# A change to a kernel

A Trainium2 kernel in Tile. Each change is traced through the code before it is run; then its result is given, and at the end why.

## The inputs

From the reference program:

~~~python
D_MODEL = 1024
BATCH = 1
SEQ = 1024
DEPTH = 1
MLA_HEADS = 8
QK_NOPE = 64
QK_ROPE = 32
V_HEAD = 64
Q_LORA = 256
KV_LORA = 128
ROPE_THETA = 10000.0
Q_BLOCK = 128
MLA_WIDTH = MLA_HEADS * V_HEAD
RWKV_HEADS = 8
RWKV_HEAD = 64
RWKV_WIDTH = RWKV_HEADS * RWKV_HEAD
DECAY_LORA = 64
A_LORA = 64
GATE_LORA = 128
GN_EPS = 64e-5
N_BRANCHES = 2
MIX_WIDTH = MLA_WIDTH + RWKV_WIDTH
FFN_HIDDEN = 2816
CONV_WIDTH = 3
NORM_EPS = 1e-6
MLA_COLS = Q_LORA + KV_LORA + QK_ROPE
RWKV_COLS = 3 * RWKV_WIDTH + A_LORA + 2 * DECAY_LORA + 2 * GATE_LORA
GATE_COLS = N_BRANCHES * D_MODEL
IN_COLS = MLA_COLS + RWKV_COLS + GATE_COLS
kernel_name = "hybrid_mla_rwkv7_gated_encoder"
~~~

The reference program's inputs, by name, type and shape:

~~~text
x: float32 [1, 1024, 1024]
positions: int32 [1, 1024]
norm_mix_g: float32 [1, 1024]
w_in: float32 [1, 1024, 4448]
b_gate: float32 [1, 2, 1024]
q_a_norm_g: float32 [1, 256]
kv_a_norm_g: float32 [1, 128]
w_uq: float32 [1, 256, 768]
w_ukv: float32 [1, 128, 1024]
qn_norm_g: float32 [1, 64]
qr_norm_g: float32 [1, 32]
kn_norm_g: float32 [1, 64]
kr_norm_g: float32 [1, 32]
shift_mu: float32 [1, 2, 1984]
w0: float32 [1, 2, 512]
w2: float32 [1, 2, 64, 512]
a0: float32 [1, 512]
a2: float32 [1, 64, 512]
g2: float32 [1, 2, 128, 512]
k_k: float32 [1, 512]
k_a: float32 [1, 512]
r_k: float32 [1, 8, 64]
ln_x_g: float32 [1, 512]
ln_x_b: float32 [1, 512]
w_o: float32 [1, 1024, 1024]
w_merge: float32 [1, 1024, 1024]
norm_ffn_g: float32 [1, 1024]
w_ffn_gate: float32 [1, 1024, 2816]
w_ffn_up: float32 [1, 1024, 2816]
ffn_conv_w: float32 [1, 3, 2816]
ffn_conv_b: float32 [1, 2816]
w_ffn_down: float32 [1, 2816, 1024]
~~~

## The kernel

This version passes the check below. Parts that the changes do not touch are left out, as marked.

~~~python
import math
from contextlib import ExitStack
import numpy as np
import concourse.bass as bass
import concourse.tile as tile
from concourse import mybir
from concourse._compat import with_exitstack
F32 = mybir.dt.float32
R = mybir.dt.float32r
I32 = mybir.dt.int32
AF = mybir.ActivationFunctionType
ALU = mybir.AluOpType
# ... lines 13 to 15 left out
D = 1024
T = 1024
FFN = 2816
NF = FFN // 128
NCH = 16
C = 64
NPAIR = 4
DECAY = math.exp(-0.5)
GN_EPS = 64e-5
EPS = 1e-6
GROUPS = ((0, 6), (6, 12), (12, 17), (17, 22))
C_ID, C_B64, C_ONE, C_CTR, C_B16, C_MF, C_TI = 0, 128, 256, 384, 512, 640, 768
C_FREQ = 1280
C_EPS = 1281
C_GNE = 1282
C_KKB = 1283
NCONST = 1284
# ... lines 33 to 38 stand in the diff
LAG = 4
PROLOGUE = {
    0: ((0, 0, "a0", 9), (0, 0, "a1", 9)), 6: ((0, 0, None, 2),), 7: ((0, 0, None, 2),), 8: ((0, 0, "inv", 9), (0, 1, "b0", 9)),
    10: ((0, 1, "b1", 9),), **{k: ((0, 1, None, 1),) for k in range(14, 20)}, 20: ((0, 1, "sb", 9),), 26: ((0, 0, "u", 9),),
    **{k: ((0, 1, None, 1),) for k in range(28, 32)}, 33: ((1, 0, "a0", 9),),
    38: ((0, 0, "y", 9),), 41: ((0, 0, "t", 9), (1, 0, "a1", 9),),
    **{k: ((1, 0, None, 1),) for k in range(48, 52)}, 52: ((1, 0, "inv", 9),), 60: ((1, 1, "b0", 9),),
}
SLOT = {
    0: ((1, 1, "b1", 9),), **{k: ((1, 1, None, 1),) for k in range(3, 9)}, 9: ((1, 1, "sb", 9),),
    **{k: ((1, 1, None, 1),) for k in range(11, 15)},
    13: ((1, 1, None, 1), (2, 0, "a0", 9), (1, 0, "u", 9)),
    14: ((1, 1, None, 1), (2, 0, "a1", 9),), 15: ((1, 0, "y", 9),), 17: ((1, 0, "t", 9),),
# ... lines 52 to 56 left out
VSPEC = (
    ("gmix", 8), ("bgate", 16), ("mp", 16), ("mn", 16), ("gqa", 2), ("gkva", 1), ("gqn", 1), ("gkn", 1),
    ("gq1", 1), ("gq2", 1), ("gkr", 1), ("w0f", 4), ("w0b", 4), ("a0", 4), ("kk", 4), ("ka", 4), ("rk", 4),
# ... lines 60 to 67 left out
T_CQ, T_CKV, T_L1, T_L2, T_GF, T_GB, T_RKV, T_GATE = 0, 2, 3, 4, 5, 6, 7, 19
NT_IN = 35
@with_exitstack
def block_kernel(ctx: ExitStack, tc: tile.TileContext, a):
    nc = tc.nc
    V, S, G = nc.vector, nc.scalar, nc.gpsimd
    mult, add, sub = ALU.mult, ALU.add, ALU.subtract
    H = (slice(0, 64), slice(64, 128))
    NOSYNC = mybir.DependencyInfo(mybir.DependencyClass.NoSync, mybir.DependencyReason.DATA)
    def pool(name, bufs=1, side="left", space=bass.MemoryType.SB):
        return tc.tile_pool(name=name, bufs=bufs, side=side, space=space, reuse_waits="tile")
    def psum(name, bufs=1, side="left"):
        return tc.tile_pool(name=name, bufs=bufs, side=side, space=PSUM, reuse_waits="tile")
# ... lines 81 to 85 left out
    def act(out, in_, func, **kw):
        name = SETS.get(func)
        if name is None:
            return S.activation(out, in_, func, **kw)
        if name != cur["set"]:
            ld = S.preload_act_table_set(name)
            for g in cur["group"]:
                tc.add_manual_dep(ld.ins, g.ins.name, NOSYNC, reason="table set order")
            if cur["load"] is not None and not cur["group"]:
                tc.add_manual_dep(ld.ins, cur["load"].ins.name, NOSYNC, reason="table set order")
            cur.update(set=name, load=ld, group=[])
        i = S.activation(out, in_, func, **kw)
        tc.add_manual_dep(i.ins, cur["load"].ins.name, NOSYNC, reason="table set order")
        cur["group"].append(i)
        return i
    cst = cp.tile([128, NCONST], F32, name="cst")
    nc.sync.dma_start(cst, a["consts"])
    vec = cp.tile([128, NVEC], F32, name="vec")
    nc.sync.dma_start(vec, a["vecs"])
    ident = cst[:, C_ID:C_ID + 128]
    b64 = cst[:, C_B64:C_B64 + 128]
    ones = cst[:, C_ONE:C_ONE + 128]
    ctr = cst[:, C_CTR:C_CTR + 128]
    b16 = cst[:, C_B16:C_B16 + 128]
    eps = cst[:, C_EPS:C_EPS + 1]
    gneps = cst[:, C_GNE:C_GNE + 1]
    kkb = cst[:, C_KKB:C_KKB + 1]
    def vc(name, i=0, rows=slice(0, 128)):
        o = VOFF[name] + i
        return vec[rows, o:o + 1]
    def dt(name, shape):
        return dr.tile(shape, F32, name=name)
    d_gate = [dt(f"d_gate{j}", [128, T]) for j in range(16)]
    d_gl = [dt(f"d_gl{d}", [128, T]) for d in range(2)]
    d_rw = {q: [dt(f"d_{q}{p}", [128, T]) for p in range(NPAIR)]
            for q in ("r", "v", "kk", "x1", "x2", "s0", "s1", "bo")}
    d_qh = [dt(f"d_qh{h}", [96, T]) for h in range(8)]
    d_ql = [dt(f"d_ql{h}", [96, T]) for h in range(8)]
    d_kh = [dt(f"d_kh{h}", [64, T]) for h in range(8)]
    d_kl = [dt(f"d_kl{h}", [64, T]) for h in range(8)]
    d_krh = dt("d_krh", [32, T])
    d_krl = dt("d_krl", [32, T])
    d_vh = dt("d_vh", [4, 128, 8, 128])
    d_vl = dt("d_vl", [4, 128, 8, 128])
    d_oa = [dt(f"d_oa{p}", [128, T]) for p in range(NPAIR)]
    d_ob = [dt(f"d_ob{p}", [128, T]) for p in range(NPAIR)]
    def halves(n=T):
        return [slice(i, i + 512) for i in range(0, n, 512)]
    def split(x, hi, lo, eng=None):
        S.copy(hi, x)
# ... lines 136 to 146 stand in the diff
        n = len(xs)
        for k, (xh, xl) in enumerate(xs):
            ws = slice(k * 128, (k + 1) * 128)
            for hs in halves():
                nc.tensor.matmul(ps[:, hs], wh[:, ws], xh[:, hs], start=(first and k == 0), stop=False)
                nc.tensor.matmul(ps[:, hs], wh[:, ws], xl[:, hs], start=False, stop=False)
            for hs in halves():
                nc.tensor.matmul(ps[:, hs], wl[:, ws], xh[:, hs], start=False, stop=(last and k == n - 1))
    def mm32(ps, w, x, first=True, last=True):
        for hs in halves():
            nc.tensor.matmul(ps[:, hs], w, x[:, hs], start=first, stop=last)
    def rsqrt_(out, ss, scale, bias):
        act(out, ss, AF.Ln, scale=scale, bias=bias)
        act(out, out, AF.Exp, scale=-0.5)
    scb_ = ExitStack()
    cbp = scb_.enter_context(pool("cbp"))
    smask = cbp.tile([128, 512], F32, name="smask")
    G.memset(smask, 1.0)
    G.memset(smask.rearrange("p (c t) -> p c t", t=C)[:, :, 0:1], 0.0)
# ... lines 166 to 200 stand in the diff
    V.tensor_scalar(c0, c0, -1.0, 1.0, op0=mult, op1=add)
    ka1 = ap_.tile([128, 4], F32, name="ka1")
    oka = VOFF["ka"]
    V.tensor_scalar(ka1, vec[:, oka:oka + 4], -1.0, 1.0, op0=mult, op1=add)
# ... lines 205 to 235 stand in the diff
        V.tensor_scalar(ang, ang, cst[:, C_FREQ:C_FREQ + 1], None, op0=mult)
        magic = 12582912.0
        for dst, off, fin in ((sinT, 0.0, 0.0), (cosT, 0.25, 0.5 * math.pi)):
            kq = tt("kq")
            V.tensor_scalar(kq, ang, 1.0 / (2 * math.pi), off, op0=mult, op1=add)
            V.tensor_scalar(kq, kq, magic, -magic, op0=add, op1=add)
            src = ang
            rest = 2 * math.pi
            for bits in (8, 8, 8, 24):
                if bits == 24:
                    cc = float(np.float32(rest))
                else:
                    m, e = math.frexp(rest)
                    cc = math.ldexp(math.floor(m * 2 ** bits), e - bits)
                rest -= cc
                V.scalar_tensor_tensor(out=dst, in0=kq, scalar=-cc, in1=src, op0=mult, op1=add)
                src = dst
            pi_ = 3.1415925
            if fin:
                V.tensor_scalar(dst, dst, fin, pi_, op0=add, op1=ALU.min)
                V.tensor_scalar(dst, dst, -pi_, None, op0=ALU.max)
# ... lines 257 to 458 stand in the diff
    wk = sb.enter_context(pool("wk"))
    def v3(t):
        return t.rearrange("p (c t) -> p c t", t=C)
    def scb():
# ... lines 463 to 469 stand in the diff
    state = {}
    def half(src):
        t = wk.tile([128, 512], F32, tag="ld", name="ld", bufs=4)
        nc.sync.dma_start(t, src)
        return t
    def dirs(d, t):
        return v3(t if d == 0 else t[:, ::-1])
    def prep_a(p, w, n, q):
        hts = (HT[w], HT[1 - w])
        Pp = wk.tile([128, NCH, C + 1], F32, tag="Pp", name="Pp")
        iP = wk.tile([128, NCH, C], F32, tag="iP", name="iP")
        pin, pex, last = Pp[:, :, 1:65], Pp[:, :, 0:64], Pp[:, :, 64:65]
        G.memset(Pp[:, :, 0:1], 1.0)
        for d in range(2):
            sg = half(d_rw[f"s{d}"][p][:, hts[d]])
            t = sg if d == 0 else sg[:, ::-1]
            V.tensor_tensor_scan(t, smask, t, 0.0, mult, add)
            act(pin[:, DS[d]], dirs(d, sg), AF.Exp, scale=-DECAY)
            act(iP[:, DS[d]], dirs(d, sg), AF.Exp, scale=DECAY)
        pcs = wk.tile([128, NCH], F32, tag="pcs", name="pcs", bufs=3)
        V.tensor_copy(pcs[:, :, None], last)
        q.update(pin=pin, pcs=pcs)
        yield "a0", 0
        BK = wk.tile([128, NCH, 128], F32, tag="BK", name="BK")
        AXk = wk.tile([128, NCH, C], F32, tag="AXk", name="AXk")
        for key, eng, dst, f in (("x1", G, BK[:, :, 0:64], iP), ("kk", V, AXk, pex), ("x2", G, BK[:, :, 64:128], iP)):
            for d in range(2):
                eng.tensor_tensor(out=dst[:, DS[d]], in0=dirs(d, half(d_rw[key][p][:, hts[d]])), in1=f[:, DS[d]], op=mult)
        q.update(BK=BK, AXk=AXk)
        yield "a1", 0
        NM = wk.tile([128, NCH, C], F32, tag="NM", name="NM")
        for c0_ in (0, 8):
            ps = scb()
            p3 = ps.rearrange("p (c t) -> p c t", t=C)
            for c in range(8):
                for h, hs in enumerate(H):
# ... lines 506 to 522 left out
        for s in range(31):
# ... lines 524 to 527 left out
            if s == 0 and "dve" in state:
                tc.add_manual_dep(t.ins, state["dve"].ins.name, NOSYNC, reason="after the recurrence's step")
# ... lines 530 to 534 left out
        for h in range(2):
            for b in range(2):
                i0 = (h * 2 + b) * 32
# ... lines 538 to 551 left out
        ps = scb()
# ... lines 553 to 562 left out
        ps = scb()
# ... lines 564 to 573 left out
    def prep_b(p, w, n, q):
# ... lines 575 to 587 left out
        for c0_ in (0, 8):
            p3 = [scb().rearrange("p (c t) -> p c t", t=C) for _ in H]
            for c in range(8):
                for j in range(2):
                    for h, hs in enumerate(H):
                        js = H[j ^ h]
# ... lines 594 to 598 left out
        for h, hs in enumerate(H):
# ... lines 600 to 627 left out
    def chain(w, q, osb):
# ... lines 629 to 655 left out
        for i in range(8):
            fin = w == 1 and i == 7
            first = w == 0 and i == 0
            ct = ctb()
            for d in range(2):
                for h, hs in enumerate(H):
                    ks = H[1 - h] if first else slice(0, 128)
# ... lines 663 to 699 left out
    def gnorm(p, w, osb):
# ... lines 701 to 703 left out
        for d in range(2):
# ... lines 705 to 707 left out
            bo = wk.tile([128, 512], F32, tag="gbo", name="gbo")
            nc.sync.dma_start(bo, d_rw["bo"][p][:, hs])
            gl = wk.tile([128, 512], F32, tag="ggl", name="ggl")
            nc.sync.dma_start(gl, d_gl[d][:, hs])
            sq = wk.tile([128, 512], F32, tag="gy", name="gsq", bufs=2)
            S.activation(sq, osb[:, d, :], AF.Square)
            yield 0
            ps = scb()
            nc.tensor.matmul(ps, b64, sq, start=True, stop=True)
            rs = wk.tile([128, 512], F32, tag="grs", name="grs")
            rsqrt_(rs, ps, 1.0 / 64, gneps)
            V.scalar_tensor_tensor(out=rs, in0=osb[:, d, :], scalar=vc("lng", p), in1=rs, op0=mult, op1=mult)
            y = wk.tile([128, 512], F32, tag="gy", name="gy", bufs=2)
            V.scalar_tensor_tensor(out=y, in0=rs if d == 0 else rs[:, ::-1], scalar=vc("lnb", p), in1=bo, op0=add, op1=add)
            yield 853
            ps = scb()
            nc.tensor.matmul(ps, g2, gl, start=True, stop=True)
            if w == 0:
                V.tensor_tensor(out=ob[:, hs], in0=ps, in1=y, op=mult)
            else:
                V.tensor_tensor(out=y, in0=ps, in1=y, op=mult)
                G.tensor_tensor(out=ob[:, hs], in0=ob[:, hs], in1=y, op=add)
            yield 853
        if w == 1:
            nc.sync.dma_start(d_ob[p], ob)
    wk0 = sb.enter_context(pool("wk0"))
    wk1_ = []
    units = [(p, w) for p in range(NPAIR) for w in range(2)]
    qs_ = [{} for _ in units]
    preps = [(prep_a(p, w, n, qs_[n]), prep_b(p, w, n, qs_[n])) for n, (p, w) in enumerate(units)]
    def advance(n, part, until=None, count=1):
        cost = 0
        while n < 8 and count > 0:
            x = next(preps[n][part], None)
            if x is None:
                break
            if x[1]:
                count -= 1
            cost += x[1]
# ... lines 747 to 753 stand in the diff
                yield from gates_gen(j, gp)
        for k, _ in enumerate(rest_of_gates()):
            for n, part, until, count in PROLOGUE.get(k, ()):
                advance(n, part, until, count)
    saR.close()
    pv = sb.enter_context(psum("pv", 1, "right"))
    wk1_.append(sb.enter_context(pool("wk1", side="right")))
    at = sb.enter_context(pool("at", side="right"))
    vh, vl = (at.tile([128, 8, 192], R, name=f"v{x}") for x in "hl")
    qk = [(at.tile([128, T], R, name=f"qh{i}"), at.tile([128, T], R, name=f"kh{i}")) for i in range(2)]
    ql, kl = at.tile([128, T], R, name="ql"), at.tile([128, T], R, name="kl")
    for qh, kh in qk:
        nc.sync.dma_start(kh[64:96, :].bitcast(F32), d_krh)
        for hs in halves():
            for t in (qh, kh):
                V.tensor_scalar(t[96:128, hs], smask[96:128, :], 0.0, None, op0=mult)
            V.tensor_scalar(kh[96:97, hs], smask[96:97, :], 0.0, 1.0, op0=mult, op1=add)
    for hs in halves():
# ... lines 772 to 774 left out
    for i in range(2):
        z = smask[:, 0:256].rearrange("p (c t) -> p c t", t=64)
        V.tensor_scalar(vh[:, 4 * i:4 * i + 4, 64:128], z, 0.0, 1.0, op0=mult, op1=add)
        V.tensor_scalar(vl[:, 4 * i:4 * i + 4, 64:128], z, 0.0, None, op0=mult)
    def maxima(h):
        qh, kh = qk[h % 2]
        mx2 = at.tile([128, 8, 2], F32, tag="mx2", name="mx2", bufs=2)
        for qt in range(8):
            for i2, hs in enumerate(halves()):
# ... lines 784 to 786 left out
                yield 213
        mx = at.tile([128, 8], F32, tag="mx", name="mx", bufs=2)
        V.tensor_tensor(out=mx, in0=mx2[:, :, 0], in1=mx2[:, :, 1], op=ALU.max)
# ... lines 790 to 803 left out
        hs = HT[part]
        nc.sync.dma_start(ql[0:96, hs].bitcast(F32), d_ql[h][:, hs])
        nc.sync.dma_start(kl[0:64, hs].bitcast(F32), d_kl[h][:, hs])
    def load_v(p, part):
        ks = slice(4 * part, 4 * part + 4)
        for dst, src in ((vh, d_vh), (vl, d_vl)):
            for i in range(2):
                nc.sync.dma_start(dst[:, ks, 128 * i:128 * i + 64].bitcast(F32), src[p, :, ks, 64 * i:64 * i + 64])
    def attention():
# ... lines 813 to 815 left out
        for part in range(2):
# ... lines 817 to 820 left out
        def values(h, q2, kt, ph, pl):
# ... lines 822 to 824 left out
            qs = HT[q2]
# ... lines 826 to 840 left out
        for h in range(8):
            qh, kh = qk[h % 2]
            nxt = maxima(h + 1) if h < 7 else iter(())
            done = 0
            for q2 in range(2):
                qs = HT[q2]
                for kt in range(8):
                    ks = slice(kt * 128, (kt + 1) * 128)
# ... lines 849 to 862 left out
                    step = q2 * 8 + kt
                    if step == 0 and h < 7:
                        load_h(h + 1)
                    while done < min(18, 18 * (step - 3) // 9):
                        cost += next(nxt, 0)
                        done += 1
                    yield cost
                    if len(late) > LAG:
                        values(*late.pop(0))
                        yield 640
        while late:
            values(*late.pop(0))
            yield 640
# ... lines 876 to 879 left out
    for u, (p, w) in enumerate(units):
# ... lines 881 to 884 left out
        for k, _ in enumerate(chain(w, qs_[u], osb)):
            for dn_, part, until, count in SLOT.get(k, ()):
                spent += advance(u + dn_, part, until, count)
            if gn and k >= GN_AT:
                spent += next(gn, None) or 0
            while spent < total * (k + 1) / 24 and sent < quota:
                x = next(att, None)
                if x is None:
                    break
                sent += x
                spent += x
        if gn:
            for _ in gn:
                pass
        gn = gnorm(p, w, osb)
        next(gn)
    for _ in att:
# ... lines 902 to 911 stand in the diff
    x2 = xp2.tile([128, 8, T], F32, name="x2")
    for j in range(8):
        nc.sync.dma_start(x2[:, j, :], a["xT"][j * 128:(j + 1) * 128, :])
    with ExitStack() as sc2:
        op = sc2.enter_context(pool("op", side="right"))
        oh = op.tile([128, 8, T], R, name="oh")
        ol = op.tile([128, 8, T], R, name="ol")
        yp = sc2.enter_context(pool("yp", side="right"))
        yh = yp.tile([128, 8, T], R, name="yh")
        yl = yp.tile([128, 8, T], R, name="yl")
        for i in range(8):
            t = yp.tile([128, T], F32, tag="gt0", name="ld")
            nc.sync.dma_start(t, (d_oa + d_ob)[i])
            split(t, oh[:, i, :], ol[:, i, :], V)
        for j in range(8):
            acc = []
            for br in range(2):
                wh, wl = wload(a["w_o"][j, :, br * 512:(br + 1) * 512], 512)
                ps = big4()
# ... lines 931 to 937 stand in the diff
            split(acc[0], yh[:, j, :], yl[:, j, :], V)
        for j in range(8):
            wh, wl = wload(a["w_merge"][j], 1024)
            ps = big4()
            mm3(ps, wh, wl, [(yh[:, k, :], yl[:, k, :]) for k in range(8)])
            V.tensor_tensor(out=x2[:, j, :], in0=ps, in1=x2[:, j, :], op=add)
    h2p = ctx.enter_context(pool("h2p", side="right"))
    h2h = h2p.tile([128, 8, T], R, name="h2h")
    h2l = h2p.tile([128, 8, T], R, name="h2l")
    fp = ctx.enter_context(pool("fp", side="right"))
    ss = big4()
    for k in range(8):
        sq = fp.tile([128, T], F32, tag="f0", name="sq2", bufs=2)
        S.activation(sq, x2[:, k, :], AF.Square)
        mm32(ss, ones, sq, k == 0, k == 7)
    rs = fp.tile([128, T], F32, tag="f1", name="rs2", bufs=2)
    rsqrt_(rs, ss, 1.0 / D, eps)
    for k in range(8):
        xn = fp.tile([128, T], F32, tag="f0", name="xn2", bufs=2)
        V.scalar_tensor_tensor(out=xn, in0=x2[:, k, :], scalar=vc("gffn", k), in1=rs, op0=mult, op1=mult)
        split(xn, h2h[:, k, :], h2l[:, k, :], V)
    h2x = [(h2h[:, k, :], h2l[:, k, :]) for k in range(8)]
    sh = fp.tile([128, 6, T], R, name="sh")
    sl = fp.tile([128, 6, T], R, name="sl")
    for gi, (f0, f1) in enumerate(GROUPS):
        for f in range(f0, f1):
            wh, wl = wload(a["w_fg"][f], 1024)
            pg = big4()
            mm3(pg, wh, wl, h2x)
            wh, wl = wload(a["w_fu"][f], 1024)
            pu = big4()
            mm3(pu, wh, wl, h2x)
            cv = fp.tile([128, T], F32, tag="f0", name="cv", bufs=2)
            S.activation(cv, pg, AF.Identity, scale=vc("cw1", f), bias=vc("cb", f))
            V.scalar_tensor_tensor(out=cv[:, 1:], in0=pg[:, :-1], scalar=vc("cw0", f), in1=cv[:, 1:], op0=mult, op1=add)
# ... lines 973 to 978 left out
        for j in range(8):
            wh, wl = wload(a["w_fd"][j, :, f0 * 128:f1 * 128], n * 128)
# ... lines 981 to 1012 left out
def _layout(x):
# ... lines 1014 to 1030 left out
    def sh(m):
        l2 = np.concatenate([m[1664:1728], z])
# ... lines 1033 to 1050 left out
        "w_in": win, "w_uq": _tiles(uq), "w_uk": _tiles(ukv[:, :, 0:64].reshape(128, 512)),
# ... lines 1052 to 1068 left out
~~~

## The check

Each version is built for the chip and then run in the instruction-level simulator with its race detector on. The run must end, and the outputs must be finite and agree with the reference within bounds. A version can fail by a data race, a semaphore race, a deadlock, NaN or inf, wrong values, a read of memory that it has not written, or a refusal by the build. The simulator fills memory that was never written with NaN and refuses most reads of bytes that still belong to an earlier tile. Tile gives a tile its slot at its first write; tiles of one tag take their slots in the order in which the code first writes them, while other ready work may be reordered; a deadlock over slots is found when the kernel is built.

## Change 1, to the kernel above

~~~diff
--- before.py
+++ after.py
@@ -33,6 +33,9 @@
 KK_SHIFT = 22
 SC_BUFS = 2
 NG_A = 8
+XORDER = (("w", 0), ("x", 0), ("x", 1), ("w", 1), ("x", 2), ("x", 3), ("m", 0, 0), ("m", 0, 1), ("m", 1, 0), ("m", 1, 1),
+          ("m", 0, 2), ("m", 1, 2), ("m", 0, 3), ("m", 1, 3), ("x", 4), ("x", 5), ("x", 6), ("x", 7), ("w", 2),
+          *(("m", t, k) for k in range(4, 8) for t in range(2)), *(("m", 2, k) for k in range(8)))
 PE_BUFS = 2
 PH_BUFS = 5
 PL_BUFS = 4
@@ -136,11 +139,11 @@
         (eng or G).tensor_tensor(out=lo, in0=x, in1=hi.bitcast(F32), op=sub)
     wpool = {}
     def wload(src, n, tag="w"):
-        wp = wpool[0]
-        raw = wp.tile([128, n], F32, tag="wraw", name=f"{tag}raw")
+        wp = wpool[tag]
+        raw = wp.tile([128, n], F32, tag=f"{tag}raw", name=f"{tag}raw")
         nc.sync.dma_start(raw, src)
-        hi = wp.tile([128, n], R, tag="whi", name=f"{tag}hi")
-        lo = wp.tile([128, n], R, tag="wlo", name=f"{tag}lo")
+        hi = wp.tile([128, n], R, tag=f"{tag}hi", name=f"{tag}hi")
+        lo = wp.tile([128, n], R, tag=f"{tag}lo", name=f"{tag}lo")
         split(raw, hi, lo)
         return hi, lo
     def mm3(ps, wh, wl, xs, first=True, last=True):
@@ -166,35 +169,85 @@
     TTt = [cbp.tile([128, NCH, C], F32, name=f"TT{d}") for d in range(2)]
     for d in range(2):
         G.memset(TTt[d], 0.0)
+    man = ExitStack()
+    man.enter_context(tc.manual_schedule(engines={mybir.EngineType.PE}))
     saR = ExitStack()
     psA = saR.enter_context(psum("psA", 2, "right"))
     hp = saR.enter_context(pool("hp", side="right"))
-    hh = hp.tile([128, 8, T], R, name="hh")
-    hl = hp.tile([128, 8, T], R, name="hl")
-    wpool[0] = saR.enter_context(pool("wpa", 2, side="right"))
-    def big():
-        return psA.tile([128, T], F32, tag="b2", name="b2")
+    rstd = hp.tile([128, T], F32, name="rstd")
+    hx = [(hp.tile([128, T], R, name=f"hh{k}"), hp.tile([128, T], R, name=f"hl{k}")) for k in range(8)]
+    wpool["w"] = saR.enter_context(pool("wpa", 2, side="right"))
     saL = ExitStack()
     psm = saL.enter_context(psum("psm", 2))
-    def mid():
-        return psm.tile([128, T], F32, tag="m2", name="m2")
+    ap_ = saL.enter_context(pool("ap"))
+    cosT, sinT = (ap_.tile([128, T], F32, name=n) for n in ("cosT", "sinT"))
+    cqh, cql = (ap_.tile([128, 2, T], R, name=n) for n in ("cqh", "cql"))
+    ckh, ckl = (ap_.tile([128, T], R, name=n) for n in ("ckh", "ckl"))
+    l1, l2 = (ap_.tile([128, T], F32, name=n) for n in ("l1", "l2"))
+    a2w = ap_.tile([128, 512], F32, name="a2w")
+    HT = (slice(0, 512), slice(512, 1024))
+    def big():
+        ps = psA.tile([128, T], F32, tag="b2", name="b2")
+        return ps
+    def up1():
+        return psm.tile([128, 512], F32, tag="up", name="up")
+    def ss1():
+        return psm.tile([128, 512], F32, tag="ss", name="ss")
+    def mmk(outs, wh, wl, x, first, last):
+        xh, xl = x
+        for o, hs in zip(outs, HT):
+            nc.tensor.matmul(o, wh, xh[:, hs], start=first, stop=False)
+            nc.tensor.matmul(o, wh, xl[:, hs], start=False, stop=False)
+        for o, hs in zip(outs, HT):
+            nc.tensor.matmul(o, wl, xh[:, hs], start=False, stop=last)
+    cqps = [big(), big()]
+    ckps = [up1(), up1()]
+    first3 = [[cqps[0][:, hs] for hs in HT], [cqps[1][:, hs] for hs in HT], ckps]
     with pool("xp") as xp:
-        xt = xp.tile([128, 8, T], F32, name="xt")
-        ss = mid()
-        for k in range(8):
-            nc.sync.dma_start(xt[:, k, :], a["xT"][k * 128:(k + 1) * 128, :])
-            sq = xp.tile([128, T], F32, tag="xsq", name="xsq", bufs=2)
-            S.activation(sq, xt[:, k, :], AF.Square)
-            mm32(ss, ones, sq, k == 0, k == 7)
-        rstd = xp.tile([128, T], F32, name="rstd")
-        rsqrt_(rstd, ss, 1.0 / D, eps)
-        for k in range(8):
-            xn = xp.tile([128, T], F32, tag="xn", name="xn", bufs=2)
-            V.scalar_tensor_tensor(out=xn, in0=xt[:, k, :], scalar=vc("gmix", k), in1=rstd, op0=mult, op1=mult)
-            split(xn, hh[:, k, :], hl[:, k, :], V)
-    hx = [(hh[:, k, :], hl[:, k, :]) for k in range(8)]
-    ap_ = saL.enter_context(pool("ap"))
+        xt = [xp.tile([128, T], F32, name=f"xt{k}") for k in range(8)]
+        acc = xp.tile([128, T], F32, name="xacc")
+        w3 = {}
+        def wl3(t):
+            w3[t] = wload(a["w_in"][t], 1024)
+        def ld(k):
+            nc.sync.dma_start(xt[k], a["xT"][k * 128:(k + 1) * 128, :])
+            hh, hl = hx[k]
+            S.activation(hh, xt[k], AF.Copy, scale=vc("gmix", k))
+            V.scalar_tensor_tensor(out=hl, in0=xt[k], scalar=vc("gmix", k), in1=hh.bitcast(F32), op0=mult, op1=sub)
+            if k == 0:
+                S.activation(acc, xt[0], AF.Square)
+            else:
+                S.activation(xt[k], xt[k], AF.Square)
+                G.tensor_tensor(out=acc, in0=acc, in1=xt[k], op=add)
+        def mm(t, k):
+            wh, wl = w3[t]
+            ws = slice(k * 128, (k + 1) * 128)
+            mmk(first3[t], wh[:, ws], wl[:, ws], hx[k], k == 0, k == 7)
+        for step in XORDER:
+            if step[0] == "w":
+                wl3(step[1])
+            elif step[0] == "x":
+                ld(step[1])
+            else:
+                mm(step[1], step[2])
+        for hs in HT:
+            ss = ss1()
+            nc.tensor.matmul(ss, ones, acc[:, hs], start=True, stop=True)
+            rsqrt_(rstd[:, hs], ss, 1.0 / D, eps)
     tp = saL.enter_context(pool("tp", 3))
+    wpool["s"] = saL.enter_context(pool("wps", 2))
+    def tt(n, tag="tp", bufs=3, dtype=F32, w=T):
+        return tp.tile([128, w], dtype, tag=tag, name=n, bufs=bufs)
+    RV = ("rt", "kt", "vt", "at")
+    def keep(i, n, dtype=F32):
+        return tt(n, RV[i], 1, dtype)
+    cqs = [keep(i, f"cq{i}") for i in range(2)]
+    for q, ps in zip(cqs, cqps):
+        V.tensor_tensor(out=q, in0=ps, in1=rstd, op=mult)
+    ckv = keep(2, "ckv")
+    for ps, hs in zip(ckps, HT):
+        V.tensor_tensor(out=ckv[:, hs], in0=ps, in1=rstd[:, hs], op=mult)
+    nc.sync.dma_start(a2w, a["w_l1"])
     c0 = ap_.tile([128, 16], F32, name="c0")
     om, on = VOFF["mp"], VOFF["mn"]
     V.tensor_tensor(out=c0, in0=vec[:, om:om + 16], in1=vec[:, on:on + 16], op=add)
@@ -205,31 +258,23 @@
     gqs = ap_.tile([128, 3], F32, name="gqs")
     for i, n in enumerate(("gqn", "gq1", "gq2")):
         V.tensor_scalar(gqs[:, i:i + 1], vc(n), 1.0 / math.sqrt(96.0), None, op0=mult)
-    def tt(n, bufs=None, tag="tp"):
-        return tp.tile([128, T], F32, tag=tag, name=n, bufs=bufs)
-    def inproj(j):
+    def inproj(j, done):
         wh, wl = wload(a["w_in"][j], 1024)
         ps = big()
-        mm3(ps, wh, wl, hx)
-        return ps
+        for k in range(8):
+            ws = slice(k * 128, (k + 1) * 128)
+            mmk([ps[:, hs] for hs in HT], wh[:, ws], wl[:, ws], hx[k], k == 0, k == 7)
+            if k == 7:
+                done(ps)
+            yield 1280
     def shift(ps, i, out):
-        S.activation(out, ps, AF.Identity, scale=c0[:, i:i + 1])
-        V.scalar_tensor_tensor(out=out[:, 1:], in0=ps[:, :-1], scalar=vc("mp", i), in1=out[:, 1:], op0=mult, op1=add)
-        V.scalar_tensor_tensor(out=out[:, :-1], in0=ps[:, 1:], scalar=vc("mn", i), in1=out[:, :-1], op0=mult, op1=add)
-    def normed(tiles, wts, gains, n, outs):
-        ssq = mid()
-        for i, t in enumerate(tiles):
-            sq = tt("sq")
-            S.activation(sq, t, AF.Square)
-            mm32(ssq, wts, sq, i == 0, i == len(tiles) - 1)
-        rs = tt("rs")
-        rsqrt_(rs, ssq, 1.0 / n, eps)
-        for t, g, o in zip(tiles, gains, outs):
-            V.scalar_tensor_tensor(out=o, in0=t, scalar=g, in1=rs, op0=mult, op1=mult)
-    cosT = ap_.tile([128, T], F32, name="cosT")
-    sinT = ap_.tile([128, T], F32, name="sinT")
+        u = tt("u", "u", 2)
+        V.tensor_tensor(out=u, in0=ps, in1=rstd, op=mult)
+        S.activation(out, u, AF.Identity, scale=c0[:, i:i + 1])
+        V.scalar_tensor_tensor(out=out[:, 1:], in0=u[:, :-1], scalar=vc("mp", i), in1=out[:, 1:], op0=mult, op1=add)
+        V.scalar_tensor_tensor(out=out[:, :-1], in0=u[:, 1:], scalar=vc("mn", i), in1=out[:, :-1], op0=mult, op1=add)
     def rotary_tables():
-        posi = tp.tile([128, T], I32, tag="tp", name="posi")
+        posi = tp.tile([128, T], I32, tag="tp", name="posi", bufs=3)
         nc.sync.dma_start(posi, a["pos"].to_broadcast([128, T]))
         ang = tt("ang")
         V.tensor_copy(ang, posi)
@@ -257,202 +302,268 @@
             else:
                 V.tensor_scalar(dst, dst, pi_, -pi_, op0=ALU.min, op1=ALU.max)
             act(dst, dst, AF.Sin)
-    rotary_tables()
-    cqs = []
-    for i in range(2):
-        ps = inproj(T_CQ + i)
-        cq = tt("cq", bufs=3, tag="cq")
-        S.copy(cq, ps)
-        cqs.append(cq)
-    ps = inproj(T_CKV)
-    ckv = tt("ckv", bufs=3, tag="cq")
-    S.copy(ckv, ps)
-    l1 = ap_.tile([128, T], F32, name="l1")
-    l2 = ap_.tile([128, T], F32, name="l2")
-    shift(inproj(T_L1), 0, l1)
-    act(l1[64:128, :], l1[64:128, :], AF.Tanh)
-    shift(inproj(T_L2), 1, l2)
-    act(l2[0:64, :], l2[0:64, :], AF.Tanh)
-    normed(cqs, ones, [vc("gqa", 0), vc("gqa", 1)], 256.0, cqs)
-    cqh = ap_.tile([128, 2, T], R, name="cqh")
-    cql = ap_.tile([128, 2, T], R, name="cql")
-    for i in range(2):
-        split(cqs[i], cqh[:, i, :], cql[:, i, :], V)
-    normed([ckv], ones, [vc("gkva")], 128.0, [ckv])
-    ckh = ap_.tile([128, T], R, name="ckh")
-    ckl = ap_.tile([128, T], R, name="ckl")
-    split(ckv, ckh, ckl, V)
+    def norm_cq():
+        sq = [tt("sq") for _ in range(2)]
+        for i in range(2):
+            S.activation(sq[i], cqs[i], AF.Square)
+        G.tensor_tensor(out=sq[0], in0=sq[0], in1=sq[1], op=add)
+        yield 3
+        rs = tt("rs")
+        for hs in HT:
+            ss = ss1()
+            nc.tensor.matmul(ss, ones, sq[0][:, hs], start=True, stop=True)
+            rsqrt_(rs[:, hs], ss, 1.0 / 256, eps)
+        for i in range(2):
+            V.scalar_tensor_tensor(out=cqs[i], in0=cqs[i], scalar=vc("gqa", i), in1=rs, op0=mult, op1=mult)
+            split(cqs[i], cqh[:, i, :], cql[:, i, :], V)
+        yield 1
+    def norm_ckv():
+        sq = tt("sq")
+        S.activation(sq, ckv, AF.Square)
+        yield 3
+        rs = tt("rs")
+        for hs in HT:
+            ss = ss1()
+            nc.tensor.matmul(ss, ones, sq[:, hs], start=True, stop=True)
+            rsqrt_(rs[:, hs], ss, 1.0 / 128, eps)
+        V.scalar_tensor_tensor(out=ckv, in0=ckv, scalar=vc("gkva"), in1=rs, op0=mult, op1=mult)
+        split(ckv, ckh, ckl, V)
+        yield 1
     def key_rope():
         kro = slice(64, 128)
         sq = tt("sqk")
         S.activation(sq[kro, :], l2[kro, :], AF.Square)
-        ssq = mid()
-        for hs in halves():
-            nc.tensor.matmul(ssq[kro, hs], cst[kro, C_ONE:C_ONE + 64], sq[kro, hs], start=True, stop=True)
+        yield 3
         rs = tt("rsk")
-        rsqrt_(rs[kro, :], ssq[kro, :], 1.0 / 32, eps[kro])
+        for hs in HT:
+            ss = ss1()
+            nc.tensor.matmul(ss[kro], cst[kro, C_ONE:C_ONE + 64], sq[kro, hs], start=True, stop=True)
+            rsqrt_(rs[kro, hs], ss[kro], 1.0 / 32, eps[kro])
         kr = tt("kr")
         V.scalar_tensor_tensor(out=kr[kro, :], in0=l2[kro, :], scalar=vc("gkr", 0, kro), in1=rs[kro, :], op0=mult, op1=mult)
+        yield 1
         A_, B_ = slice(64, 96), slice(96, 128)
-        ka, kb = tt("ka", 2, "hi"), tt("kb", 2, "lo")
+        ka, kb = keep(0, "ka"), keep(1, "kb")
         V.tensor_tensor(out=ka[A_, :], in0=kr[A_, :], in1=cosT[A_, :], op=mult)
         V.tensor_tensor(out=kb[A_, :], in0=kr[B_, :], in1=sinT[B_, :], op=mult)
         V.tensor_tensor(out=ka[A_, :], in0=ka[A_, :], in1=kb[A_, :], op=sub)
         V.tensor_tensor(out=ka[B_, :], in0=kr[B_, :], in1=cosT[B_, :], op=mult)
         V.tensor_tensor(out=kb[B_, :], in0=kr[A_, :], in1=sinT[A_, :], op=mult)
         V.tensor_tensor(out=ka[B_, :], in0=ka[B_, :], in1=kb[B_, :], op=add)
-        krh = tp.tile([128, T], R, tag="tp", name="krh")
-        krl = tp.tile([128, T], R, tag="tp", name="krl")
+        krh, krl = keep(2, "krh", R), keep(3, "krl", R)
         split(ka[kro, :], krh[kro, :], krl[kro, :], V)
         for dst, src in ((d_krh, krh), (d_krl, krl)):
             nc.sync.dma_start(dst[0:16, :], src[64:80, :].bitcast(F32))
             nc.sync.dma_start(dst[16:32, :], src[96:112, :].bitcast(F32))
-    key_rope()
-    a2w = ap_.tile([128, 512], F32, name="a2w")
-    nc.sync.dma_start(a2w, a["w_l1"])
-    w2b = ap_.tile([64, 512], F32, name="w2b")
-    nc.sync.dma_start(w2b, a["w_l2"])
-    def hilo(x):
-        hi = tp.tile([128, T], R, tag="hi", name="hi", bufs=2)
-        lo = tp.tile([128, T], R, tag="lo", name="lo", bufs=2)
-        split(x, hi, lo, V)
-        return hi, lo
+        yield 0
+    def up(ps, wh, wl, xs, hs):
+        n = len(xs)
+        for k, (xh, xl) in enumerate(xs):
+            ws = slice(k * 128, (k + 1) * 128)
+            nc.tensor.matmul(ps, wh[:, ws], xh[:, hs], start=(k == 0), stop=False)
+            nc.tensor.matmul(ps, wh[:, ws], xl[:, hs], start=False, stop=False)
+            nc.tensor.matmul(ps, wl[:, ws], xh[:, hs], start=False, stop=(k == n - 1))
     cqx = [(cqh[:, i, :], cql[:, i, :]) for i in range(2)]
-    def up_q(j):
-        wh, wl = wload(a["w_uq"][j], 256)
-        ps = mid()
-        mm3(ps, wh, wl, cqx)
-        return ps
-    def up_k(j):
-        wh, wl = wload(a["w_uk"][j], 128)
-        ps = mid()
-        mm3(ps, wh, wl, [(ckh, ckl)])
-        return ps
-    def mla_nope(j):
-        for up, g, dh, dl in ((up_q, gqs[:, 0:1], d_qh, d_ql), (up_k, vc("gkn"), d_kh, d_kl)):
-            ps = up(j)
-            o = tt("qn")
-            normed([ps], b64, [g], 64.0, [o])
-            hi, lo = hilo(o)
-            for dst, src in ((dh, hi), (dl, lo)):
-                for i in range(2):
-                    nc.sync.dma_start(dst[2 * j + i][0:64, :], src[64 * i:64 * i + 64, :].bitcast(F32))
+    ckx = [(ckh, ckl)]
+    def hnorm(sq, wts, n, ps, gains, outs):
+        ss = ss1()
+        nc.tensor.matmul(ss, wts, sq, start=True, stop=True)
+        rs = tt("rsh", "hs", 4, w=512)
+        rsqrt_(rs, ss, 1.0 / n, eps)
+        for p_, g, o in zip(ps, gains, outs):
+            V.scalar_tensor_tensor(out=o, in0=p_, scalar=g, in1=rs, op0=mult, op1=mult)
+    def mla_nope(j, isq):
+        xs, src, g, dh, dl = ((cqx, "w_uq", gqs[:, 0:1], d_qh, d_ql), (ckx, "w_uk", vc("gkn"), d_kh, d_kl))[0 if isq else 1]
+        wh, wl = wload(a[src][j], 128 * len(xs), "s")
+        i0 = 0 if isq else 1
+        hi, lo = keep(i0, "hi", R), keep(2 + i0, "lo", R)
+        for hs in HT:
+            ps = up1()
+            up(ps, wh, wl, xs, hs)
+            sq = tt("sqh", "hs", 4, w=512)
+            S.activation(sq, ps, AF.Square)
+            yield 2
+            o = tt("oh", "hs", 4, w=512)
+            hnorm(sq, b64, 64.0, [ps], [g], [o])
+            split(o, hi[:, hs], lo[:, hs], V)
+            yield 1
+        for dst, src in ((dh, hi), (dl, lo)):
+            for i in range(2):
+                nc.sync.dma_start(dst[2 * j + i][0:64, :], src[64 * i:64 * i + 64, :].bitcast(F32))
     def mla_rope():
-        qs = []
-        for i in range(2):
-            ps = up_q(4 + i)
-            q = tt("q1", 3, "cq")
-            S.copy(q, ps)
-            qs.append(q)
-        normed(qs, b16, [gqs[:, 1:2], gqs[:, 2:3]], 32.0, qs)
-        q1, q2 = qs
-        for half, (x, y, op) in enumerate(((q1, q2, sub), (q2, q1, add))):
-            o, t = tt("o"), tt("t")
-            V.tensor_tensor(out=o, in0=x, in1=cosT, op=mult)
-            G.tensor_tensor(out=t, in0=y, in1=sinT, op=mult)
-            V.tensor_tensor(out=o, in0=o, in1=t, op=op)
-            hi, lo = hilo(o)
-            for dst, src in ((d_qh, hi), (d_ql, lo)):
+        ws = [wload(a["w_uq"][4 + i], 256, "s") for i in range(2)]
+        hi, lo = keep(0, "hi", R), keep(1, "lo", R)
+        hi2, lo2 = keep(2, "hi2", R), keep(3, "lo2", R)
+        for hs in HT:
+            sqs, pss = [], []
+            for i in range(2):
+                ps = up1()
+                up(ps, *ws[i], cqx, hs)
+                sq = tt("sqh", "hs", 4, w=512)
+                S.activation(sq, ps, AF.Square)
+                sqs.append(sq)
+                pss.append(ps)
+            G.tensor_tensor(out=sqs[0], in0=sqs[0], in1=sqs[1], op=add)
+            yield 3
+            q1, q2 = (tt("q", "hs", 4, w=512) for _ in range(2))
+            hnorm(sqs[0], b16, 32.0, pss, [gqs[:, 1:2], gqs[:, 2:3]], [q1, q2])
+            for x, y, op, h_, l_ in ((q1, q2, sub, hi, lo), (q2, q1, add, hi2, lo2)):
+                t = tt("t", "ht", 2, w=512)
+                o = tt("o", "ht", 2, w=512)
+                V.tensor_tensor(out=o, in0=x, in1=cosT[:, hs], op=mult)
+                G.tensor_tensor(out=t, in0=y, in1=sinT[:, hs], op=mult)
+                V.tensor_tensor(out=o, in0=o, in1=t, op=op)
+                split(o, h_[:, hs], l_[:, hs], V)
+            yield 2
+        for half, (h_, l_) in enumerate(((hi, lo), (hi2, lo2))):
+            for dst, src in ((d_qh, h_), (d_ql, l_)):
                 for h in range(8):
                     nc.sync.dma_start(dst[h][64 + 16 * half:80 + 16 * half, :], src[16 * h:16 * h + 16, :].bitcast(F32))
     def mla_v():
-        wh, wl = wload(a["w_uv"], 512)
-        for kt in range(0, 8, 2):
-            ps = mid()
-            for j in range(2):
-                ks = slice((kt + j) * 128, (kt + j + 1) * 128)
-                o = ps[:, j * 512:(j + 1) * 512]
-                nc.tensor.matmul(o, ckh[:, ks], wh, start=True, stop=False)
-                nc.tensor.matmul(o, ckl[:, ks], wh, start=False, stop=False)
-                nc.tensor.matmul(o, ckh[:, ks], wl, start=False, stop=True)
-            hi = tp.tile([128, T], R, tag="hi", name="vhi", bufs=2)
-            lo = tp.tile([128, T], R, tag="lo", name="vlo", bufs=2)
-            S.copy(hi, ps)
-            V.tensor_tensor(out=lo, in0=ps, in1=hi.bitcast(F32), op=sub)
+        raw = tt("uvraw", "tp", 3, w=512)
+        nc.sync.dma_start(raw, a["w_uv"])
+        wh, wl = (tt(n, "ht", 2, R, w=512) for n in ("uvh", "uvl"))
+        split(raw, wh, wl)
+        for kt in range(8):
+            if kt % 2 == 0:
+                hi, lo = keep(kt // 2 % 2, "vhi", R), keep(2 + kt // 2 % 2, "vlo", R)
+            ps = up1()
+            ks = slice(kt * 128, (kt + 1) * 128)
+            nc.tensor.matmul(ps, ckh[:, ks], wh, start=True, stop=False)
+            nc.tensor.matmul(ps, ckl[:, ks], wh, start=False, stop=False)
+            nc.tensor.matmul(ps, ckh[:, ks], wl, start=False, stop=True)
+            js = HT[kt % 2]
+            S.copy(hi[:, js], ps)
+            V.tensor_tensor(out=lo[:, js], in0=ps, in1=hi[:, js].bitcast(F32), op=sub)
             for dst, src in ((d_vh, hi), (d_vl, lo)):
-                for j in range(2):
-                    nc.sync.dma_start(dst[:, :, kt + j, :].rearrange("a p c -> p a c"),
-                                      src[:, j * 512:(j + 1) * 512].bitcast(F32).rearrange("p (a c) -> p a c", a=4))
-    def rw_in(p):
-        rt, kt, vt = tt("rt", 1, "rt"), tt("kt", 1, "kt"), tt("vt", 1, "vt")
-        shift(inproj(T_RKV + 3 * p), 4 + p, rt)
-        nc.sync.dma_start(d_rw["r"][p], rt)
-        shift(inproj(T_RKV + 3 * p + 1), 8 + p, kt)
-        shift(inproj(T_RKV + 3 * p + 2), 12 + p, vt)
-        nc.sync.dma_start(d_rw["v"][p], vt)
-        return rt, kt, vt
-    def rw_prep(p, rt, kt, vt):
+                nc.sync.dma_start(dst[:, :, kt, :].rearrange("a p c -> p a c"),
+                                  src[:, js].bitcast(F32).rearrange("p (a c) -> p a c", a=4))
+            yield 0
+    rkv = {}
+    def rw_done(p, q):
+        def done(ps):
+            t = keep(q, "rkv"[q] + "t")
+            shift(ps, 4 + 4 * q + p, t)
+            if q != 1:
+                nc.sync.dma_start(d_rw["rkv"[q]][p], t)
+            rkv[p, q] = t
+        return done
+    def rw_prep(p):
         cs = slice(p * 128, (p + 1) * 128)
-        at = tt("at", 1, "at")
+        w2b = tp.tile([64, 128], F32, tag="w2b", name="w2b", bufs=2)
+        nc.sync.dma_start(w2b, a["w_l2"][:, cs])
+        at = keep(3, "at")
         for dst, wt, src, bias, key in (
             (at, a2w[0:64, cs], l1[0:64, :], vc("a0", p), None),
             (None, a2w[64:128, cs], l1[64:128, :], vc("w0f", p), "s0"),
-            (None, w2b[:, cs], l2[0:64, :], vc("w0b", p), "s1"),
+            (None, w2b, l2[0:64, :], vc("w0b", p), "s1"),
         ):
-            ps = mid()
-            mm32(ps, wt, src)
             if dst is None:
                 dst = tt("sg")
-            act(dst, ps, AF.Sigmoid, bias=bias)
+            for hs in HT:
+                ps = up1()
+                nc.tensor.matmul(ps, wt, src[:, hs], start=True, stop=True)
+                act(dst[:, hs], ps, AF.Sigmoid, bias=bias)
+                yield 0
             if key:
                 nc.sync.dma_start(d_rw[key][p], dst)
+        while (p, 1) not in rkv:
+            yield 0
+        kt = rkv[p, 1]
         sq = tt("sq")
         S.activation(sq, kt, AF.Square, scale=vc("kk", p))
-        ssq = mid()
-        mm32(ssq, b64, sq)
-        nr = tt("nr")
-        V.tensor_scalar(nr, ssq, 1e-24, None, op0=ALU.max)
-        act(nr, nr, AF.Ln, scale=float(2.0 ** KK_SHIFT))
-        act(nr, nr, AF.Exp, scale=-0.5, bias=kkb)
-        kk = tt("kk")
-        V.scalar_tensor_tensor(out=kk, in0=kt, scalar=vc("kk", p), in1=nr, op0=mult, op1=mult)
-        nc.sync.dma_start(d_rw["kk"][p], kk)
-        nb = tt("nb")
-        V.scalar_tensor_tensor(out=nb, in0=at, scalar=-1.0, in1=kk, op0=mult, op1=mult)
-        for h in range(2):
-            nc.sync.dma_start(d_rw[("x1", "x2")[h]][p][H[h], :], nb[H[h], :])
         kf = tt("kf")
         S.activation(kf, at, AF.Identity, scale=vc("ka", p), bias=ka1[:, p:p + 1])
         G.tensor_tensor(out=kf, in0=kf, in1=kt, op=mult)
         for h in range(2):
             nc.sync.dma_start(d_rw[("x2", "x1")[h]][p][H[h], :], kf[H[h], :])
-        rk = tt("rk")
-        V.scalar_tensor_tensor(out=rk, in0=rt, scalar=vc("rk", p), in1=kf, op0=mult, op1=mult)
-        bs = mid()
-        mm32(bs, b64, rk)
+        yield 4
+        nr = tt("nr")
+        for hs in HT:
+            ss = ss1()
+            nc.tensor.matmul(ss, b64, sq[:, hs], start=True, stop=True)
+            V.tensor_scalar(nr[:, hs], ss, 1e-24, None, op0=ALU.max)
+        act(nr, nr, AF.Ln, scale=float(2.0 ** KK_SHIFT))
+        act(nr, nr, AF.Exp, scale=-0.5, bias=kkb)
+        V.scalar_tensor_tensor(out=nr, in0=kt, scalar=vc("kk", p), in1=nr, op0=mult, op1=mult)
+        nc.sync.dma_start(d_rw["kk"][p], nr)
+        V.scalar_tensor_tensor(out=at, in0=at, scalar=-1.0, in1=nr, op0=mult, op1=mult)
+        for h in range(2):
+            nc.sync.dma_start(d_rw[("x1", "x2")[h]][p][H[h], :], at[H[h], :])
+        yield 0
+        while (p, 0) not in rkv:
+            yield 0
+        rk = kf
+        V.scalar_tensor_tensor(out=rk, in0=rkv[p, 0], scalar=vc("rk", p), in1=kf, op0=mult, op1=mult)
+        yield 3
+        while (p, 2) not in rkv:
+            yield 0
         bo = tt("bo")
-        V.tensor_tensor(out=bo, in0=bs, in1=vt, op=mult)
+        for hs in HT:
+            bs = ss1()
+            nc.tensor.matmul(bs, b64, rk[:, hs], start=True, stop=True)
+            V.tensor_tensor(out=bo[:, hs], in0=bs, in1=rkv[p, 2][:, hs], op=mult)
+            yield 0
         nc.sync.dma_start(d_rw["bo"][p], bo)
+    def gate_done(j, gp):
+        def done(ps):
+            for hs in HT:
+                gt = gp.tile([128, 512], F32, tag="gt", name="gt", bufs=1)
+                V.tensor_tensor(out=gt, in0=ps[:, hs], in1=rstd[:, hs], op=mult)
+                nc.sync.dma_start(d_gate[j][:, hs], gt)
+        return done
     def gates_gen(j, gp):
-        wh, wl = wload(a["w_in"][T_GATE + j], 1024)
-        ps = big()
-        for k in range(8):
-            mm3(ps, wh[:, k * 128:(k + 1) * 128], wl[:, k * 128:(k + 1) * 128], hx[k:k + 1], k == 0, k == 7)
-            if k < 7:
-                yield 1280
-        for hs in halves():
-            gt = gp.tile([128, 512], F32, tag="gt", name="gt", bufs=1)
-            S.activation(gt, ps[:, hs], AF.Identity, bias=vc("bgate", j))
-            nc.sync.dma_start(d_gate[j][:, hs], gt)
-        yield 1280
-    def gates(j0, j1, gp):
-        for j in range(j0, j1):
-            for _ in gates_gen(j, gp):
-                pass
+        yield from inproj(T_GATE + j, gate_done(j, gp))
+    def l1_done(ps):
+        shift(ps, 0, l1)
+        act(l1[64:128, :], l1[64:128, :], AF.Tanh)
+    def l2_done(ps):
+        shift(ps, 1, l2)
+        act(l2[0:64, :], l2[0:64, :], AF.Tanh)
+    def gl_done(d):
+        def done(ps):
+            gl = tt("gl")
+            shift(ps, 2 + d, gl)
+            act(gl, gl, AF.Sigmoid)
+            nc.sync.dma_start(d_gl[d], gl)
+        return done
+    def weave(bg, threads, live):
+        threads = list(threads)
+        run, k = [], 0
+        def part():
+            while len(run) < live and threads:
+                run.append([0, threads.pop(0)])
+            for e in run:
+                if e[0] <= k:
+                    x = next(e[1], None)
+                    run.remove(e)
+                    if x is not None:
+                        e[0] = k + x + 1
+                        run.append(e)
+                    return True
+            return False
+        for gen in bg:
+            for _ in gen:
+                k += 1
+                part()
+        while run or threads:
+            k += 1
+            part()
+    def mla():
+        yield norm_cq()
+        yield norm_ckv()
+        for j in range(NPAIR):
+            yield mla_nope(j, True)
+            yield mla_nope(j, False)
+    weave([inproj(T_L2, l2_done), inproj(T_L1, l1_done)], [norm_cq(), norm_ckv()], 1)
+    rotary_tables()
+    weave([gates_gen(j, tp) for j in range(NG_A)],
+          [mla_nope(j, i) for j in range(NPAIR) for i in (True, False)] + [mla_v(), key_rope(), mla_rope()], 2)
     for p in range(NPAIR):
-        rkv = rw_in(p)
-        rw_prep(p, *rkv)
-        if p == 0:
-            mla_v()
-        if p == 1:
-            mla_rope()
-        mla_nope(p)
-        gates(p * NG_A // 4, (p + 1) * NG_A // 4, tp)
-    for d in range(2):
-        gl = tt("gl")
-        shift(inproj(T_GF + d), 2 + d, gl)
-        act(gl, gl, AF.Sigmoid)
-        nc.sync.dma_start(d_gl[d], gl)
+        bg = [inproj(T_RKV + 3 * p + q, rw_done(p, q)) for q in (1, 0, 2)]
+        if p == NPAIR - 1:
+            bg += [inproj(T_GF + d, gl_done(d)) for d in range(2)]
+        weave(bg, [rw_prep(p)], 1)
     saL.close()
     sb = ExitStack()
     pw = sb.enter_context(psum("pw"))
@@ -463,7 +574,6 @@
         return pw.tile([128, 512], F32, tag="sc", name="sc", bufs=SC_BUFS)
     def ctb():
         return pw.tile([128, 2, C], F32, tag="ct", name="ct", bufs=CT_BUFS)
-    HT = (slice(0, 512), slice(512, 1024))
     DS = (slice(0, 8), slice(8, 16))
     mk = cst[:, C_MF:C_MF + 128]
     mo = mk[:, None, :].to_broadcast([128, 4, 128])
@@ -747,7 +857,6 @@
             if x[0] == until:
                 break
         return cost
-    tc_man = sb.enter_context(tc.manual_schedule(engines={mybir.EngineType.PE}))
     with pool("gp", 1, side="right") as gp:
         def rest_of_gates():
             for j in range(NG_A, 16):
@@ -902,10 +1011,11 @@
         next(gn, None)
     for _ in gn:
         pass
+    man.close()
     sb.close()
     scb_.close()
     psc = ctx.enter_context(psum("psc", 4))
-    wpool[0] = ctx.enter_context(pool("wpc", 2))
+    wpool["w"] = ctx.enter_context(pool("wpc", 2))
     def big4():
         return psc.tile([128, T], F32, tag="b4", name="b4")
     xp2 = ctx.enter_context(pool("xp2"))
@@ -931,7 +1041,7 @@
                 mm3(ps, wh, wl, [(oh[:, 4 * br + k, :], ol[:, 4 * br + k, :]) for k in range(4)])
                 gt = yp.tile([128, T], F32, tag=f"gt{br}", name=f"gt{br}")
                 nc.sync.dma_start(gt, d_gate[8 * br + j])
-                act(gt, gt, AF.Sigmoid)
+                act(gt, gt, AF.Sigmoid, bias=vc("bgate", 8 * br + j))
                 V.tensor_tensor(out=gt, in0=ps, in1=gt, op=mult)
                 acc.append(gt)
             V.tensor_tensor(out=acc[0], in0=acc[0], in1=acc[1], op=add)
~~~

### Trace

1. The hunks, in order.
 - XORDER constant: order of loads and first matmuls.
 - wload: pools and tags keyed "w" or "s".
 - `man` opens PE manual scheduling early. hp gains `rstd`. psm now holds tags "up" and "ss", [128,512] each. xp, `mmk` and the first three projections are rewritten.
 - tp tags: tp(3), rt/kt/vt/at(1), u(2), hs(4), ht(2), w2b(2), gt(1). New wps pool.
 - inproj becomes a generator; shift scales by rstd.
 - norms, nope, rope, v and rw_prep become generators run by `weave`.
 - HT moves earlier; tc_man is removed, `man.close()` added; wpool["w"] reassigned; bgate moves to the late Sigmoid.

2. PSUM size. psA holds 2 tiles of 4096 B, so 4 banks. psm holds 2 "up" and 2 "ss", each one bank, so 4 more. The total is 8 of 8: it fits, and "up" has exactly two slots.

3. SBUF at the tp stage, in bytes.
 - cst 5136; vec about 768 (visible names give 88 columns; lng, lnb, gffn, cw and cb are guessed at 104).
 - cbp 10240; hp 17·4096 = 69632; wpa 24576.
 - ap 43008 plus about 128 for c0, ka1 and gqs.
 - tp 12288+16384+8192+8192+4096+1024+2048 = 52224; wps 6·1024 = 6144.
 - The sum is about 211856 against about 212,800. It fits by about 1 KiB. NVEC is in lines left out, so this is tight rather than proven.

4. XORDER. w0 and w1 fill both "whi" slots. `("w", 2)` stands before m(0,4..7), so its S.copy waits for w0's last matmul, m(0,7). Does m(0,7) need w2? Its operands are w3[0] and hx[7], and x7 stands before w2. PE proceeds, w0 is released, and m(2,k) comes last. No cycle.

5. First groups. cqps[0] and cqps[1] take four banks, ckps the two "up" banks. Every 512-column output is its own bank, with start at k==0 and stop at k==7, so no group clears another's bits. `acc` is written by Square of xt[0] before the adds. The Square of xt[k] into itself follows both of its readers. The sums of squares use "ss", whose slots are free.

6. Algebra. hx is x·gmix without rstd; rstd depends only on the token (the column), so scaling the output by rstd is equal. cq, ckv, shift and gates all multiply by rstd. The gate bias appears later as `act(gt, gt, AF.Sigmoid, bias=vc("bgate", 8 * br + j))`, matching d_gate's index. GpSimd touches only SBUF in the new adds. A ScalarE Copy with a pointer scale fits func(scale·in+bias).

7. First weave, live=1: norm_cq, then norm_ckv. Tag tp holds sq, sq, rs in three slots. The ss matmul needs only sq[0]. norm_ckv's Square waits for the released sq. Closed.

8. Second weave, live=2, threads q0,k0,…,q3,k3,v,key_rope,rope. Stepping `part`:
 - k=1: q0 fills an "up", yields 2, due 4. k=2: k0 fills the other, due 5.
 - k=4: q0's hnorm reads its ps, due 6. k=5: k0's, due 7.
 - k=6, 7: second halves. k=9, 10: hnorms. k=11: q0 ends. k=12: k0 ends.
 At most two "up" tiles live between matmul and hnorm. Can q1 overlap q0 on rt/vt? q1 joins the run at k=12 and starts at k=13, after both. Each pair takes 12 steps; k3 ends at k=48.

9. v with key_rope.
 - k=49: v kt0. k=50: key seg 1 (yield 3, due 54). k=51, 52, 53: kt1, 2, 3.
 - k=54: key seg 2 (due 56). k=55: kt4. k=56: key seg 3. k=57: kt5. k=58: key ends.
 At k=56 `ka, kb = keep(0, "ka"), keep(1, "kb")` wants slot rt while vhi(4,5) is half written. Does that lock? ka on VectorE waits for kt5's copy and DMA. The kt5 matmul, S.copy and lo subtract need nothing from ka, and VectorE is not manually ordered. kt6's hi then waits for kb, which follows ka. Only waiting results.

10. v with mla_rope. At k=59 the run becomes [v, rope]: v does kt6, next due 60, run [rope, v]. At k=60 rope's first segment runs:
 `for i in range(2): ps = up1(); up(ps, *ws[i], cqx, hs)`, then `yield 3`, due 64. Both ps are kept in `pss`. Run is [v, rope].
 At k=61 v is due and runs kt7: `ps = up1()` and three matmuls into it. At k=62 v ends. At k=64 rope resumes with `hnorm(sqs[0], b16, 32.0, pss, …)`.

11. Slots of "up" in code order: kt5, kt6, rope0, rope1, kt7. With two slots, rope0 takes kt5's and rope1 takes kt6's; kt7 can only take rope0's or rope1's. When is either released? The last reader of each is `V.scalar_tensor_tensor(out=o, in0=p_, scalar=g, in1=rs, …)` in hnorm. That needs rs, made by rsqrt_ from ss, made by `nc.tensor.matmul(ss, wts, sq, start=True, stop=True)`, issued at k=64.

12. Can PE run that ss matmul before kt7's? `man.enter_context(tc.manual_schedule(engines={mybir.EngineType.PE}))` now covers this phase, so PE keeps code order: kt7 (k=61) before rope's ss matmul (k=64). kt7 waits for rope0's or rope1's slot; both wait for the ss matmul; the ss matmul stands behind kt7. The cycle is closed. The switch's engines argument and the removal of the later tc_man show it is meant to fix PE order.

13. Could kt6 or the background change this? The 8 gates yield 8 times each, so k reaches 64 inside the weave, and the same k arithmetic applies without them. Gate matmuls use psA and free nothing in psm. kt6's release, after key's kt/at tiles, only lets rope1 in. The "ss" tag has free slots but is not what blocks. A third "up" slot does not exist, by step 2.

14. Remaining places. In rw_prep, live=1, each "up" tile is read by Sigmoid before the next pair is needed. The `while (p, 1) not in rkv` loops end because k, r, v are drained first in bg. For p=3 the `rkv` tiles are kept until rw_prep ends, and gl uses tp and u. wpool["w"] is reassigned before the late wload calls. HT is defined before all uses. man closes before sb's pools do.

15. Weighing. The space sum is tight but fits on the visible numbers. The arithmetic and banks hold. The cycle over the two "up" slots in step 11 follows from a fixed generator order and does not depend on timing, so it is certain once PE order is fixed. The forecast is that the build finds a slot deadlock at mla_v's last key tile against mla_rope's two held tiles. The residual doubt lies in the exact meaning of the manual schedule and in the space sum.

Verdict before the run: it deadlocks (chance of passing: 7 in 100).

### Result

The version deadlocked.

~~~text
DeadlockException: Deadlock detected!
Tile w2b_2230 (needed by I-2231, InstDMACopy from kernel.py::454) is waiting for a slot of tag 'w2b' (without tag= or offset=, a tile's tag is its name) of pool 'tp' (bufs=2); all of that tag's slots are held by w2b_1746, w2b_1988.
Tile whi_1829 (needed by I-1831, InstTensorCopy from kernel.py::138) is waiting for a slot of tag 'whi' (without tag= or offset=, a tile's tag is its name) of pool 'wpa' (bufs=2); all of that tag's slots are held by whi_1516, whi_1735.
Tile wraw_1975 (needed by I-1976, InstDMACopy from kernel.py::144) is waiting for a slot of tag 'wraw' (without tag= or offset=, a tile's tag is its name) of pool 'wpa' (bufs=2); all of that tag's slots are held by wraw_1827, wraw_1905.
Tile up_1604 (needed by I-1605, InstMatmult from kernel.py::432) is waiting for a slot of tag 'up' (without tag= or offset=, a tile's tag is its name) of pool 'psm' (bufs=2); all of that tag's slots are held by up_1579, up_1588.
If the tiles on a line above must be live at the same time, raise bufs= for their tag or give some of them another tag.
  line 1175, in kernel: with tile.TileContext(nc, schedule_with_timeline_sim=True) as tc:
~~~

## Trying a fix

Steps 10 to 12 found this fault. The message's up_1604, needed by matmul I-1605, is the kt7 tile; up_1579 and up_1588, nine numbers apart, are mla_rope's two held tiles. The w2b, whi and wraw lines wait behind it. A repair must keep mla_v's tiles out of mla_rope's gap.

~~~diff
--- before.py
+++ after.py
@@ -558,6 +558,7 @@
     weave([inproj(T_L2, l2_done), inproj(T_L1, l1_done)], [norm_cq(), norm_ckv()], 1)
     rotary_tables()
-    weave([gates_gen(j, tp) for j in range(NG_A)],
-          [mla_nope(j, i) for j in range(NPAIR) for i in (True, False)] + [mla_v(), key_rope(), mla_rope()], 2)
+    weave([gates_gen(j, tp) for j in range(NG_A - 1)],
+          [mla_nope(j, i) for j in range(NPAIR) for i in (True, False)] + [mla_v(), key_rope()], 2)
+    weave([gates_gen(NG_A - 1, tp)], [mla_rope()], 1)
     for p in range(NPAIR):
         bg = [inproj(T_RKV + 3 * p + q, rw_done(p, q)) for q in (1, 0, 2)]
~~~

The first weave drains mla_v before mla_rope starts, so between mla_rope's two "up" tiles and its ss matmul PE has only gate work, which uses psA. Each half then frees both slots before the next half asks. All eight gates still run and no pool grows. The risk is a hidden fault in the rw_prep weaves, the later gates or the values, none reached so far; in code order their tags have enough slots. Chance of passing: 72 in 100.

The patched version passed the check.

The run confirms that separating `mla_rope` from `mla_v` clears the deadlock, and shows no hidden fault; the patched version was not run on a chip. The patch cures the fault. It gives up the overlap of `mla_rope` with the end of `mla_v`, and holds back one gate. It costs no overlap with `key_rope`, which had ended at k=58, before `mla_rope` started at k=60. `weave` could instead start `mla_rope` once `mla_v` has ended. The sentence before the run that a repair must keep `mla_v`'s tiles out of the gap is too strict: copying each `ps` of `mla_rope` to SBUF before the gap would free the slots without the ss matmul. That was not run. No run tested the change's other hunks alone.

## Why change 1 failed

The rule, slots plus fixed PE order, comes from the code and the message: a tile waiting for a slot must not stand on PE ahead of the matmul that leads to that slot's release. Before the change `mla_rope` copied each `ps` to SBUF before the next `up_q`, the parts ran one after another, and this phase lay outside `tc.manual_schedule`.

On a chip. The build stops while the instructions are being ordered, so no program exists and nothing reaches a chip.

The trace in hindsight. The forecast was right. Steps 10 to 12 decided it, and the recount of k agrees. Step 3 guessed 104 further `vec` columns for names whose sizes stand in left-out lines; the patched version keeps the same pools and builds, which settles the space doubt. The doubt in steps 12 and 15 about the manual schedule is settled in substance: the message shows `up_1604` blocked with both slots held. The `ka`/vhi interleaving that step 9 closed also stands in the patched version.

To carry over. When generators are interleaved under a fixed PE order, count for each PSUM tag the tiles one generator holds across a `yield`, and check that the slots left are enough for the tiles that the other generators' matmuls need at once before the matmul that leads to their release. The pairs of `mla_nope` pass this count with one "up" tile each; `mla_rope` holds both slots and leaves none.
